# A change to a kernel

A Trainium2 kernel in raw Bass. Each change is traced through the code before it is run; then its result is given, and at the end why.

## The inputs

From the reference program:

~~~python
D_MODEL = 2048
BATCH = 1
SEQ = 1024
DEPTH = 1
D_MIX = D_MODEL
D_HGRN = D_MIX // 2
D_GLA = D_MIX - D_HGRN
HGRN_DK = 128
HGRN_HEADS = D_HGRN // HGRN_DK
HGRN_DV = D_HGRN // HGRN_HEADS
GLA_HEADS = 4
GLA_DK_TOTAL = D_GLA // 2
GLA_DK = GLA_DK_TOTAL // GLA_HEADS
GLA_DV = D_GLA // GLA_HEADS
GLA_GATE_RANK = 16
GLA_GATE_TAU = 16.0
PLE_DIM = 256
CHUNK = 64
EPS = 1e-6
IN_SPLITS = [D_HGRN, D_HGRN, D_HGRN, D_HGRN,
             GLA_DK_TOTAL, GLA_DK_TOTAL, D_GLA, D_GLA,
             GLA_GATE_RANK]
D_IN = sum(IN_SPLITS)
kernel_name = "hgrn2_gla_parallel_heads_ple"
_drawn_inputs = setup_inputs
def setup_inputs(seed: int = 0) -> dict:
    key = jax.random.key(seed)
    ks = jax.random.split(key, 16)
    f32 = jnp.float32
    nrm = lambda k, shape, s: (jax.random.normal(k, shape, f32) * s)
    gain = lambda k, shape: 1.0 + 0.02 * jax.random.normal(k, shape, f32)
    return {
        "x": jax.random.normal(ks[0], (BATCH, SEQ, D_MODEL), f32),
        "p": jax.random.normal(ks[1], (DEPTH, BATCH, SEQ, PLE_DIM), f32),
        "norm_mix_w": gain(ks[2], (DEPTH, D_MODEL)),
        "w_in": nrm(ks[3], (DEPTH, D_MODEL, D_IN), D_MODEL ** -0.5),
        "hgrn_lb": nrm(ks[4], (DEPTH + 1, D_HGRN), 0.1),
        "gla_gate_w2": nrm(ks[5], (DEPTH, GLA_GATE_RANK, GLA_DK_TOTAL), GLA_GATE_RANK ** -0.5),
        "gla_gate_b": nrm(ks[6], (DEPTH, GLA_DK_TOTAL), 0.01),
        "hgrn_norm_w": gain(ks[7], (DEPTH, D_HGRN)),
        "gla_norm_w": gain(ks[8], (DEPTH, D_GLA)),
        "w_out": nrm(ks[9], (DEPTH, D_MIX, D_MODEL), D_MIX ** -0.5),
        "ple_proj": nrm(ks[10], (DEPTH, PLE_DIM, D_MODEL), PLE_DIM ** -0.5),
        "ple_norm_w": gain(ks[11], (DEPTH, D_MODEL)),
        "ple_gate_norm_w": gain(ks[12], (DEPTH, D_MODEL)),
        "ple_gate_w": nrm(ks[13], (DEPTH, D_MODEL, D_MODEL), D_MODEL ** -0.5),
        "ple_gate_b": nrm(ks[14], (DEPTH, D_MODEL), 0.01),
        "final_norm_w": gain(ks[15], (D_MODEL,)),
    }
def setup_inputs(seed=0):
    import zlib
    import numpy as np
    out = dict(_drawn_inputs(seed))
    spreads = {}
    factors = {'norm_mix_w': 3.28,
     'hgrn_lb': 8.0,
     'gla_gate_b': 30.002,
     'hgrn_norm_w': 86.989,
     'gla_norm_w': 91.462,
     'ple_norm_w': 200.0,
     'ple_gate_norm_w': 64.0,
     'ple_gate_b': 200.0,
     'final_norm_w': 20.712}
    for name, (base, spread) in spreads.items():
        noise = np.random.default_rng([zlib.crc32(name.encode()), seed]).standard_normal(out[name].shape)
        drawn = base * np.exp(spread * noise) if base else spread * noise
        out[name] = __import__('jax').numpy.asarray(drawn.astype(out[name].dtype))
    for name, factor in factors.items():
        out[name] = (out[name] * factor).astype(out[name].dtype)
    return out
~~~

## The kernel

This version passes the check below. Parts that the changes do not touch are left out, as marked.

~~~python
from contextlib import ExitStack
import numpy as np
import concourse.bass as bass
from concourse import mybir
F32 = mybir.dt.float32
F32R = mybir.dt.float32r
U8 = mybir.dt.uint8
ALU = mybir.AluOpType
ACT = mybir.ActivationFunctionType
AX = mybir.AxisListType
P = 128
SEQ, D = 1024, 2048
KT = D // P
HALVES = 2
TH = SEQ // HALVES
C = 128
NC_ = TH // C
LEVELS = 7
NH, NG = 8, 4
HEADS = NH + NG
PLE = 256
RANK = 16
EPS = 1e-6
# ... lines 24 to 27 left out
TOKEN_TILES = 6
SLABS_H, SLABS_G = 4, 6
I_SLABS = NH * SLABS_H + NG * SLABS_G
E_SLABS, E_TILES = 2, HALVES * KT
OUT_SLABS = 28
GATE_SLABS = OUT_SLABS
# ... lines 34 to 37 left out
S_OUT = E_SLABS + HALVES * I_SLABS
S_GATE = S_OUT + OUT_SLABS
HK = KT // 2
# ... lines 41 to 55 left out
G_TILES = [gate_tile(n, j) + (n, j) for n in range(GATE_SLABS) for j in range(2) if gate_tile(n, j)]
G_NO = {(n, j): q for q, (h, c, n, j) in enumerate(G_TILES)}
TOKEN_FIRST = HK
def part_done(n, j=1):
    return tile_done(t_of(S_OUT)) + 2 * n + j
def gate_done(n, j=1):
    return part_done(OUT_SLABS + n, j)
# ... lines 63 to 70 left out
        return (HK if a in (22, 20) else 0) + k
# ... lines 72 to 78 left out
def slab_columns():
# ... lines 80 to 84 left out
    cols = []
# ... lines 86 to 93 left out
class Steps:
    def __init__(self, eng, sem, spacer):
        self.eng, self.sem, self.n, self.spacer = eng, sem, 0, spacer
    def mark(self, ins):
        ins.then_inc(self.sem, 1)
        self.n += 1
    def wait(self):
        if self.n:
            self.eng.wait_ge(self.sem, self.n)
# ... lines 103 to 111 left out
def build(nc, x_feat, p, slabs, w_glr, w2, vec, lb_rows, masks, restart, ident_d, out, e_scratch, y_scratch, w_sums, t_sums, h_kept, h_signed, e_ready):
    with ExitStack() as ctx:
# ... lines 114 to 117 left out
        act_hi = sb("act_hi", [P, KT, TH], F32R)
        act_lo = sb("act_lo", [P, KT, TH], F32R)
        feat = sb("feat", [P, KT, TH])
        w_hi = [sb(f"w_hi{i}", [P, 2, 1024], F32R) for i in range(2)]
        w_lo = [sb(f"w_lo{i}", [P, 2, 1024], F32R) for i in range(2)]
        w_raw = [sb(f"w_raw{j}", [P, 1024]) for j in range(2)]
        work = sb("work", [P, 22, TH])
# ... lines 125 to 138 left out
        ident = sb("ident", [P, P])
        ones = sb("ones", [P, P])
# ... lines 141 to 171 left out
        mask_f32 = work[:, 17:21, :].rearrange("p n t -> p (n t)")[:, 0:LEVELS * TH // 2]
        glr_raw = work[:, 17:21, :].rearrange("p n t -> p (n t)")[:, 4 * TH - KT * RANK:]
# ... lines 174 to 179 left out
        r_h = [glr_t, state_h[:, 0:TH]]
        f_r = [glr_t]
        e_in = [unit(16), unit(19), unit(18)]
        e_back = [unit(20), unit(21), unit(18), r_e0[:, :]]
        t_in = [restart_sb[:, :], glr_t, unit(16), unit(19)] + [feat[:, 4 + u, :] for u in range(4)]
        gate_t = [state_g[:, TH:2 * TH], x_lv2[:, :], state_h[:, TH:2 * TH]]
        sq = [unit(17), unit(21)]
        h_in = [glr_r[:, :].bitcast(F32), None, unit(20)]
        def tile(h, c):
            return (feat if h == 0 else work)[:, bass.ds(c, 1), :].rearrange("p o n -> p (o n)")
        def gate_at(h, c):
            return ((feat, work)[h] if h == c // HK else (work, feat)[h])[:, c if h == c // HK else (c + HK) % KT, :]
# ... lines 192 to 194 left out
        h_in[1] = glr_all[:, 0:TH].bitcast(F32)
        early = [e_in, [unit(17), unit(20), unit(21)]]
# ... lines 197 to 200 left out
        g_vec = vecs[:, 32 + 3 * HEADS:32 + 3 * HEADS + 3 * KT]
# ... lines 202 to 209 left out
        o_ss, o_var, o_r, o_tmp = small[:, 36:40], small[:, 40:44], small[:, 44:48], small[:, 48:52]
        def bank(name):
            return ctx.enter_context(nc.psum_tensor(name, [P, 512], F32))
        acc = [bank("acc0"), bank("acc1")]
        lv_ps = [bank("lv0"), bank("lv1")]
        so_ps = [bank("so0"), bank("so1")]
# ... lines 216 to 229 stand in the diff
        ROWS_X, ROWS_E, ROWS_H, ROWS_F = (1, 2), (3, 4), (5, 6), (7, 8)
        rows_ps = {1: lv_ps[0], 2: lv_ps[1], 3: so_ps[0], 4: so_ps[1], 5: lv_ps[0], 6: lv_ps[1], 7: so_ps[1]}
        const_loaded, glrw_loaded = sem("const_loaded"), sem("glrw_loaded")
        const_ready = sem("const_ready")
        lb_arg, lb_exp = sem("lb_arg"), sem("lb_exp")
        first_loaded = sem("first_loaded")
# ... lines 236 to 239 left out
        w_hi_ready, w_lo_ready = sem("w_hi_ready"), sem("w_lo_ready")
        act_hi_ready, act_lo_ready = sem("act_hi_ready"), sem("act_lo_ready")
# ... lines 242 to 250 left out
        acc_ready = sem("acc_ready")
# ... lines 252 to 283 left out
        rows_ready, rvar_ready, ry0_ready = sem("rows_ready"), sem("rvar_ready"), sem("ry0_ready")
# ... lines 285 to 287 left out
        f_scaled, out_stored = sem("f_scaled"), sem("out_stored")
        tok_ready, tok_factor, tok_scaled = sem("tok_ready"), sem("tok_factor"), sem("tok_scaled")
        diag_ready, fbc_ready = sem("diag_ready"), sem("fbc_ready")
        cols_hi, cols_lo = sem("cols_hi"), sem("cols_lo")
        z_arg, z_sig = sem("z_arg"), sem("z_sig")
        z_sum, z_sq, z_var, z_y0 = sem("z_sum"), sem("z_sq"), sem("z_var"), sem("z_y0")
# ... lines 294 to 314 left out
        LATE_SCALES = range(8, KT)
# ... lines 316 to 322 left out
        out_banks = [acc[0], acc[1], tr_ps, ms_ps]
        out_free = [acc_free[0], acc_free[1], sem("tr_free"), sem("ms_free")]
# ... lines 325 to 332 left out
        def gate_place(n, j):
            return n % 2 * 2 + j
        def gate_turn(n):
            base = 10 if gate_place(n, 0) else OUT_PAIR + WIDE + 10
            return base + n // 2
        def gate_freed(n):
            return tile_free(gate_turn(n))
# ... lines 340 to 346 left out
        def fill_no(a, k):
            return FILL_NO[a] + k + 1
# ... lines 349 to 375 left out
        def _(sp):
            W_OUT = E_SLABS + I_SLABS
# ... lines 378 to 547 left out
            sp.wait_ge(act_lo_ready, fill_no(14, HK - 1))
            for n in range(GATE_SLABS):
# ... lines 550 to 555 left out
                if 1 <= n <= 4:
                    for k in (2 * n - 2, 2 * n - 1):
                        sp.wait_ge(t2_made, k + 1)
                        sp.dma_start(t_sums[7, k], work[:, HK + k, :]).then_inc(t2_stored, 16)
                if n - 1 in EARLY_AT:
                    store_early(n - 1)
                if n + 1 < GATE_SLABS:
# ... lines 563 to 573 left out
                        load_tile(G_NO[n + 1, j])
                if n == 4:
                    sp.wait_ge(copied, 2 * HK * 64)
                    sp.wait_ge(summed, 2 * HK * 64)
                if n + 3 < GATE_SLABS:
                    load_slab(S_GATE + n + 3)
# ... lines 580 to 597 stand in the diff
                              (ls_ready, 1), (o_copied, 1), (y_ready, 1), (masked, 2), (y_stored, 16),
                              (e_added, 1)):
                pool.sem_inc(s, credit)
            for k in range(0, KT, 2):
                pool.wait_ge(x_loaded[k // 4], 16)
                if k >= 8:
                    pool.wait_ge(x_added, k - 7)
                nc.gpsimd.tensor_tensor(x_sq[k % 8], feat[:, k, :], feat[:, k, :], ALU.mult).then_inc(x_even, 1)
# ... lines 606 to 608 left out
            def add_to(dst, src):
                return g.dma_start(dst, src, accum_op=ALU.add, max_dma_last_dim=4096)
            W_OUT = E_SLABS + I_SLABS
            def weight_sums(u, c):
                row, u0, no = W_OUT + u * KT, 4 * u, u * HK + c
                a11, a12, a21, a22 = slabs[row + c, 0], slabs[row + c, 1], slabs[row + HK + c, 0], slabs[row + HK + c, 1]
                s1, s2, s3, s4 = (w_sums[u0 + i, c] for i in range(4))
# ... lines 616 to 636 left out
            T1, T2, T3, T4 = (t_sums[u] for u in range(4))
            for c in range(0, HK, 2):
                pool.wait_ge(y_stored, (HEADS + c + 1) * 16 + 32)
                b11, b12n = flat(y_scratch[0], c, 2), flat(y_scratch[1], c, 2)
                g.dma_start(flat(T1, c, 2), b11).then_inc(t_copied, 16)
                g.dma_start(flat(T3, c, 2), b12n).then_inc(t_copied, 16)
                pool.wait_ge(t_copied, c * 16 + 32)
                add_to(flat(T1, c, 2), b12n).then_inc(t_summed, 16)
# ... lines 645 to 647 left out
            for c in range(0, HK, 2):
                g.dma_start(flat(T2, c, 2), flat(T1, c, 2)).then_inc(t_copied, 16)
            n_copied += HK // 2 * 16
            pool.wait_ge(t_copied, n_copied)
            def load_t(a, k):
                src = {10: T1, 11: T2, 12: T3, 13: T4, 14: y_scratch[1, HK:KT]}[a]
                u = t_place(a, k)
                if a > 10:
                    pool.wait_ge(act_lo_ready, FILL_NO[a] + k + 1 - T_BUFS + (2 if a == 11 and k < 2 else 0))
# ... lines 657 to 714 left out
        def _(pe):
            def passes(ps, lhs_hi, lhs_lo, rhs_hi, rhs_lo, start, stop):
                nc.tensor.matmul(ps, lhs_lo, rhs_hi, start=start, stop=False)
                nc.tensor.matmul(ps, lhs_hi, rhs_lo, start=False, stop=False)
                return nc.tensor.matmul(ps, lhs_hi, rhs_hi, start=False, stop=stop)
            def slab(g, par, pair, hooks=None, fill=None, frees=False, turned=False):
                hooks = hooks or {}
                pe.wait_ge(acc_free[par], pair + 1)
                for step in range(KT):
# ... lines 724 to 730 left out
                    cols = slice((k % 8) * P, (k % 8 + 1) * P)
# ... lines 732 to 786 left out
            def state_update(R, nb, h):
                pe.wait_ge(ktpos_ready, R + 1)
                pe.wait_ge(o_copied, R + 1)
                for c in range(NC_ - h):
                    last = nc.tensor.matmul(so_view(nb, c), kt_pos[:, c * P:(c + 1) * P],
                                            v_pos[:, c * nb * P:(c + 1) * nb * P], start=True, stop=True)
                last.then_inc(su_ready, 1)
            def level(R, l):
# ... lines 795 to 797 left out
                for c in range(2):
                    queries = x_lv[l % 3][:, 2 * C:4 * C].rearrange("p (b n) -> p b n", b=2)
                    scores = lv_ps[l % 2][:, 0:2 * C].rearrange("p (b n) -> p b n", b=2)
                    last = nc.tensor.matmul(scores[:, :, c * half:(c + 1) * half], x_lv[l % 3][:, c * C:(c + 1) * C],
                                            queries[:, :, c * half:(c + 1) * half], start=True, stop=True)
                last.then_inc(lv_ready, 1)
            def readout(R, nb, h):
# ... lines 805 to 807 left out
                for c in range(NC_):
                    nc.tensor.matmul(so_view(nb, c), attn[:, c * C:(c + 1) * C],
                                     v_pos[:, c * nb * P:(c + 1) * nb * P], start=True, stop=h == 0 and c == 0)
                    if h or c:
                        last = nc.tensor.matmul(so_view(nb, c), qb[:, c * C:(c + 1) * C],
                                                s_in_t[:, c * nb * P:(c + 1) * nb * P], start=False, stop=True)
                last.then_inc(o_ready, 1)
            def o_transpose(R, nb, logit_no=None, glr_half=None):
# ... lines 816 to 820 left out
                for vb in range(nb):
                    for c in range(NC_):
                        last = nc.tensor.transpose((tr_ps, ms_ps)[vb][:, c * P:(c + 1) * P],
# ... lines 824 to 832 left out
            def glr_product(h):
# ... lines 834 to 836 left out
                for k in range(KT):
                    nc.tensor.matmul(ms_ps[:, :], glr_all[:, k * 2 * RANK:k * 2 * RANK + P], act_lo[:, k, :], start=(k == 0), stop=False)
                    last = nc.tensor.matmul(ms_ps[:, :], glr_all[:, k * 2 * RANK:k * 2 * RANK + P], act_hi[:, k, :], start=False, stop=(k == KT - 1))
# ... lines 840 to 851 left out
            def hgrn_iteration(h, n, rec_nb, first=False):
                r0 = h * HEADS + n
                R = r0 - 1
                hooks = [{}, {}, {}, {}]
                if rec_nb:
                    rec_h = 0 if first else h
                    hooks = rec_hooks(R, rec_nb, rec_h) + [{1: lambda: readout(R, rec_nb, rec_h)}]
# ... lines 859 to 864 left out
                for j in range(SLABS_H):
                    slab(n * SLABS_H + (s_in(h) + j), j % 2, n * 2 + (pair + j // 2), hooks[j],
                         fill=h if first and j == 0 else None)
            def gla_iteration(h, m, rec_nb, frees=False):
                r0 = h * HEADS + (m + NH)
                R = r0 - 1
                hooks = rec_hooks(R, rec_nb, h) + [
# ... lines 872 to 877 left out
                for j in range(SLABS_G):
                    slab(m * SLABS_G + (s_in(h) + NH * SLABS_H + j), j % 2, m * 3 + (pair + j // 2), hooks[j],
                         frees=frees and j == SLABS_G - 1, turned=frees and h == 1 and j == SLABS_G - 1)
            pe.wait_ge(const_ready, 1)
            for _ in range(20):
                nc.tensor.matmul(tr_ps[:, 0:P], ones[:, :], ones[:, :], start=True, stop=True)
            for t in range(E_TILES):
                es, e, h = t // KT, t % KT // 2, t % 2
                pe.wait_ge(acc_free[h], t // 2 + 1)
                cols = slice(e * P, (e + 1) * P)
                for k in range(2):
# ... lines 889 to 891 left out
                    elif t % KT == 0 or (t == 4 and k == 1):
                        pe.wait_ge(w_hi_ready, es * 2 + (k + 1))
                        pe.wait_ge(w_lo_ready, es * 2 + (k + 3))
# ... lines 895 to 898 left out
                    last = passes(acc[h][:, :], w_hi[es][:, k, cols], w_lo[es][:, k, cols],
                                  act_hi[:, a, :], act_lo[:, a, :], k == 0, k == 1)
                last.then_inc(acc_ready, 1)
# ... lines 902 to 914 left out
            out_hooks = {n: last_head[n] for n in range(6)}
            out_hooks[20] = {2: lambda: row_sums(ROWS_E[0], e_added, KT + 1, e_sum[0])}
            out_hooks[26] = {2: lambda: row_sums(ROWS_H[0], h_added, 24, h_sum[0])}
            out_hooks[24] = {2: lambda: row_sums(ROWS_E[1], e_added, 2 * KT + 1, e_sum[1])}
            for n in range(OUT_SLABS):
                out_parts(n, out_hooks.get(n, {}))
            def gate_parts(n, hooks):
# ... lines 922 to 986 stand in the diff
            A = nc.scalar.activation
            act.preload_act_table_set("natural_log_exp_and_others")
            def split_weights(g, par, js=(0, 1)):
                if not isinstance(g, int):
                    act.wait_ge(acc_ready, tile_done(t_of(g - 2)))
                elif g >= 4:
                    act.wait_ge(acc_ready, slab_done(g - 2))
                elif g >= 2:
                    act.wait_ge(acc_ready, tile_done((g - 2) * KT + KT - 1))
                for j in js:
                    act.wait_ge(raw_loaded[j], g * 16 + 16)
                    nc.scalar.copy(w_hi[par][:, j, :], w_raw[j][:, :]).then_inc(w_hi_ready, 1)
            def softplus(no, src, ready_sem, ready_val, bias=None):
                act.wait_ge(ready_sem, ready_val)
                act.wait_ge(ls_ready, no + 1)
                st.mark(A(t1, src, ACT.Abs) if bias is None else A(t1, src, ACT.Abs, bias=bias))
                st.wait()
                st.mark(A(t1, t1, ACT.Exp, scale=-1.0))
                st.wait()
                A(t1, t1, ACT.Ln, bias=1.0).then_inc(sp_ready, 1)
            def sigmoid(no):
                act.wait_ge(ls_ready, no + 2)
                A(t2, t2, ACT.Exp).then_inc(sig_ready, 1)
            def row_rsqrt(no, dst, tmp):
                act.wait_ge(rvar_ready, no)
                st.mark(A(tmp, rows_ps[no][:, :], ACT.Ln))
                st.wait()
                A(dst, tmp, ACT.Exp, scale=-0.5).then_inc(ry0_ready, 1)
            def fill_high(a, k):
                if a == 0:
                    if k == E_SPLIT:
                        act.wait_ge(acc_ready, tile_done(E_TILES - 1))
                    act.wait_ge(xn_ready, k + 1)
                elif a in GROUPS:
                    if k == 0:
                        act.wait_ge(acc_ready, part_done(4 * (a - 9) - 1))
                    act.wait_ge(t_in_loaded[t_place(a, k)], t_turn(a, k) * 16 + 16)
                elif a in GATE_GROUPS:
                    if k == 0:
                        act.wait_ge(acc_ready, gate_done({21: 3, 22: 7, 23: 11, 20: 15, 24: 19}[a]))
# ... lines 1027 to 1031 left out
                elif a == 4:
                    act.wait_ge(hs_ready, (k if k < HK else HK + k) + 1)
                    if k < HK:
                        act.wait_ge(acc_ready, part_done(OUT_SLABS - 5))
                    else:
                        if k < KT - 2:
                            act.wait_ge(act_free, 14 + ((k - HK) // 2 + 1))
                        else:
                            act.wait_ge(acc_ready, part_done(OUT_SLABS - 1))
                else:
                    if k < KT - 2:
                        act.wait_ge(act_free, {1: 0, 2: 7}[a] + (k // 2 + 1))
                    else:
                        act.wait_ge(acc_ready, slab_done({1: s_in(1), 2: S_OUT}[a] - 1))
# ... lines 1046 to 1049 left out
                place, src, scale = act_place(a, k), fill_src(a, k), fill_scale(a, k)
# ... lines 1051 to 1073 left out
            def v_copy(R, nb):
                act.wait_ge(vtr_ready, R + 1)
                v = v_pos[:, 0:NC_ * nb * P].rearrange("p (c b n) -> p c b n", b=nb, n=P)
                for vb in range(nb):
                    ins = nc.scalar.copy(v[:, :, vb, :], (tr_ps, ms_ps)[vb][:, :].rearrange("p (c n) -> p c n", n=P))
# ... lines 1079 to 1084 left out
            def o_squares(R, nb):
                act.wait_ge(o_copied, R + 2)
                for c in range(NC_):
                    ins = A(junk[:, c * nb * P:(c + 1) * nb * P], on_pos[:, c * nb * P:(c + 1) * nb * P],
# ... lines 1089 to 1356 left out
            def part_copy(n, j):
                c = 2 * GATE_PARTS[n][1] + j
                act.wait_ge(acc_ready, gate_done(n, j))
                at = gate_place(n, j)
                act.wait_ge(*tile_stored(KT + c))
                act.wait_ge(act_lo_ready, fill_no(4, HK + c))
                dst = feat[:, HK + c, :]
                nc.scalar.copy(dst, out_banks[at][:, :]).then_inc(out_free[at], 1)
            def g_sigmoid(q):
                h, c = G_TILES[q][0:2]
                act.wait_ge(logit_at, q + 1)
                A(gate_at(h, c), gate_at(h, c), ACT.Sigmoid, bias=g_vec[:, 3 * c:3 * c + 1]).then_inc(sig_ready, 1)
            def g_square(q):
# ... lines 1370 to 1378 left out
                A(sq[q % 2], gate_at(h, c), ACT.Square).then_inc(g2_sq, 1)
                if h == 1 and TOKEN_FIRST <= c < TOKEN_FIRST + N_TOK:
                    A(gate_at(h, c), gate_at(h, c), ACT.Copy, scale=g_vec[:, 3 * c + 2:3 * c + 3]).then_inc(fw_ready, 1)
            for n in range(GATE_SLABS):
                before = [G_NO[n - 1, j] for j in range(2)] if (n - 1, 0) in G_NO else []
                if n + 1 < GATE_SLABS and n:
# ... lines 1385 to 1387 left out
                if n + 1 < GATE_SLABS and n:
# ... lines 1389 to 1394 left out
                if n in (2, 22):
                    act.preload_act_table_set("natural_log_exp_and_others")
                    if n == 2:
                        row_rsqrt(ROWS_H[1], r_h[1], h_sum[1])
                    else:
                        row_rsqrt(ROWS_F[0], f_r[0], g_sum[0])
# ... lines 1401 to 1404 left out
                    for j in range(2):
                        part_copy(n, j)
                if (n, 0) in G_NO and n < GATE_SLABS - 1:
                    g_sigmoid(G_NO[n, 0])
                if before:
                    g_square(before[0])
# ... lines 1411 to 1452 stand in the diff
            st = Steps(vec_e, vec_steps, lambda: v.memset(vec_dummy[:, :], 0.0))
            def newton(r, y0, var, tmp):
                st.mark(v.tensor_tensor(tmp, y0, y0, ALU.mult))
                st.wait()
                st.mark(v.tensor_tensor(tmp, tmp, var, ALU.mult))
                st.wait()
                st.mark(v.tensor_scalar(tmp, tmp, -0.5, 1.5, ALU.mult, ALU.add))
                st.wait()
                return v.tensor_tensor(r, y0, tmp, ALU.mult)
            def low_weights(g, par, js=(0, 1)):
                for j in js:
                    vec_e.wait_ge(w_hi_ready, g * 2 + (j + 1))
                    v.tensor_tensor(w_lo[par][:, j, :], w_raw[j][:, :], w_hi[par][:, j, :].bitcast(F32),
                                    ALU.subtract).then_inc(w_lo_ready, 1)
            def row_factors(no, dst, total):
                vec_e.wait_ge(rows_ready, no)
                v.tensor_scalar(rows_ps[no][:, :], rows_ps[no][:, :], 1.0 / D, EPS, ALU.mult, ALU.add).then_inc(rvar_ready, 1)
                vec_e.wait_ge(ry0_ready, no)
                st.mark(newton(dst, dst, rows_ps[no][:, :], total))
                st.wait()
            def fill_low(a, k):
                vec_e.wait_ge(act_hi_ready, fill_no(a, k))
                place, src, scale = act_place(a, k), fill_src(a, k), fill_scale(a, k)
                if scale is None:
                    v.tensor_tensor(act_lo[:, place, :], src, act_hi[:, place, :].bitcast(F32), ALU.subtract
                                    ).then_inc(act_lo_ready, 1)
                else:
                    v.scalar_tensor_tensor(out=act_lo[:, place, :], in0=src, scalar=scale,
                                           in1=act_hi[:, place, :].bitcast(F32), op0=ALU.mult, op1=ALU.subtract
                                           ).then_inc(act_lo_ready, 1)
            def x_add(no, src):
                vec_e.wait_ge(x_squared, no + (1 - KT // 2))
                v.tensor_tensor(sq_sum[:, :], sq_sum[:, :], src, ALU.add).then_inc(x_added, 1)
                vec_e.wait_ge(x_added, no + 1)
            def x_scale(k, r):
                x = feat[:, bass.ds(k, 1), :].rearrange("p o n -> p (o n)")
                v.tensor_tensor(x, x, r, ALU.mult).then_inc(xn_ready, 1)
            def log_sigmoid(no, src):
                vec_e.wait_ge(sp_ready, no + 1)
                st.wait()
                v.scalar_tensor_tensor(out=t2, in0=src, scalar=0.0, in1=t1, op0=ALU.min, op1=ALU.subtract
                                       ).then_inc(ls_ready, 1)
            def silu(sig, dst, src, scale, par):
                vec_e.wait_ge(sig_ready, sig + 1)
                v.scalar_tensor_tensor(out=dst, in0=src, scalar=scale, in1=t2, op0=ALU.mult, op1=ALU.mult
                                       ).then_inc(acc_free[par], 1)
            def rec_begin(R):
                st.wait()
                v.tensor_tensor(kt.rearrange("p (b c n) -> p b c n", b=2, n=C), chunk_last(b_t, C),
                                b_t.rearrange("p (b c n) -> p b c n", b=2, n=C), ALU.subtract).then_inc(kt_arg, 1)
# ... lines 1503 to 1527 left out
            def state_chain(R, nb, state, h):
# ... lines 1529 to 1533 left out
                for c in range(NC_ - h):
# ... lines 1535 to 1537 left out
                    if h or c:
                        ins = v.scalar_tensor_tensor(out=dst, in0=s_in_t[:, c * w:(c + 1) * w], scalar=e_last[:, c:c + 1],
                                                     in1=ps, op0=ALU.mult, op1=ALU.add)
                    else:
                        ins = v.tensor_copy(dst, ps)
                    st.mark(ins) if c < NC_ - 1 - h else ins.then_inc(s_ready, 1)
            def o_copy(R, nb):
# ... lines 1545 to 1548 left out
                for c in range(NC_):
                    ps = so_ps[(c * nb) // NC_][:, (c * nb) % NC_ * P:((c * nb) % NC_ + nb) * P]
                    ins = v.scalar_tensor_tensor(out=on_pos[:, c * w:(c + 1) * w], in0=v_pos[:, c * w:(c + 1) * w],
                                                 scalar=diag[:, c:c + 1], in1=ps, op0=ALU.mult, op1=ALU.add)
                    st.mark(ins) if c < NC_ - 1 else ins.then_inc(o_copied, 1)
            def o_norm(R, nb):
# ... lines 1555 to 1560 left out
                for c in range(NC_):
                    ins = v.tensor_scalar(on_pos[:, c * w:(c + 1) * w], on_pos[:, c * w:(c + 1) * w],
                                          o_r[:, c:c + 1], None, ALU.mult)
                    st.mark(ins) if c < NC_ - 1 else ins.then_inc(on_ready, 1)
            def y_out(R, nb):
                norm_col = 2 if nb == 1 else 1
                vec_e.wait_ge(ontr_ready, R + 1)
                for vb in range(nb):
                    ins = v.scalar_tensor_tensor(out=y_tiles[:, vb * TH:(vb + 1) * TH], in0=(tr_ps, ms_ps)[vb][:, :],
# ... lines 1570 to 1933 left out
            def g_part(n, j):
                what, i = GATE_PARTS[n]
                c = 2 * i + j
                at = gate_place(n, j)
# ... lines 1938 to 1991 left out
            def g_sum_up(q):
                h, c = G_TILES[q][0:2]
                vec_e.wait_ge(sig_ready, SIG_GATE + q + 1)
                st.wait()
                if q in BY_DMA:
                    v.tensor_tensor(gate_at(h, c), e_in[q % 3], gate_at(h, c), ALU.mult).then_inc(g2_sum, 1)
                    return
                st.mark(v.tensor_tensor(e_in[q % 3], e_in[q % 3], gate_at(h, c), ALU.mult))
                st.wait()
                v.tensor_tensor(gate_at(h, c), h_in[q % 3], e_in[q % 3], ALU.add).then_inc(g2_sum, 1)
            def g_add(q):
                h = G_TILES[q][0]
                vec_e.wait_ge(g2_sq, q + 1)
                v.tensor_tensor(g_sum[h], g_sum[h], sq[q % 2], ALU.add).then_inc(g2_ready, 1)
                vec_e.wait_ge(g2_ready, q + 1)
            def f_scale(n):
                v.scalar_tensor_tensor(out=gate_at(0, n), in0=gate_at(0, n), scalar=g_vec[:, 3 * n + 2:3 * n + 3], in1=f_r[0],
                                       op0=ALU.mult, op1=ALU.mult).then_inc(f_scaled, 1)
            LAST = len(G_TILES) - 1
            for n in range(GATE_SLABS):
                before = [G_NO[n - 1, j] for j in range(2)] if (n - 1, 0) in G_NO else []
                if n + 1 < GATE_SLABS and n:
# ... lines 2014 to 2016 left out
                if n + 1 < GATE_SLABS and n:
# ... lines 2018 to 2020 left out
                if n == 2:
                    row_factors(ROWS_H[1], r_h[1], h_sum[1])
                    st.mark(v.memset(g_sum[1], 0.0))
                    st.wait()
                elif n == 22:
                    row_factors(ROWS_F[0], f_r[0], g_sum[0])
# ... lines 2027 to 2031 left out
                if n < GATE_SLABS - 1:
# ... lines 2033 to 2041 left out
                    for u in SCALES_AT.get(n, ()):
                        f_scale(u)
                    g_part(n, 1)
                    if (n, 1) in G_NO:
                        g_logits(n, 1)
                        g_embed(G_NO[n, 1])
# ... lines 2048 to 2113 stand in the diff
    for l in range(LEVELS):
        s = 1 << l
        u = np.arange(C // 2)[None, :]
        same = j // (2 * s) == u // s
        out[:, l, 0, :, :] = (same & (j % (2 * s) < s))[:, None, :]
        out[:, l, 1, :, :] = (same & (j % (2 * s) >= s))[:, None, :]
    return out.reshape(C, LEVELS * 2 * C)
def kernel(**inputs):
# ... lines 2122 to 2138 left out
    g_vec = np.stack([by_tile(a["ple_gate_b"][0]), by_tile(a["ple_norm_w"][0]), by_tile(a["final_norm_w"])], axis=2)
    vec = np.concatenate([by_tile(a["norm_mix_w"][0]), by_tile(a["ple_gate_norm_w"][0]),
                          head_vec.reshape(P, -1), g_vec.reshape(P, -1), np.zeros((P, KT), np.float32)], axis=1)
    restart = np.ones((P, TH), np.float32)
    restart[:, 0:2 * C:C] = 0.0
    restart[:, 3 * C - 1::C] = 0.0
    x_kept = in_positions(a["x"].reshape(HALVES, TH, D))
    arrays = {
# ... lines 2147 to 2155 left out
        "ident": np.eye(P, dtype=np.float32),
# ... lines 2157 to 2164 left out
    t_sums = nc.dram_tensor("t_sums", (8, KT // 2, P, TH), F32, kind="Internal").ap()
# ... lines 2166 to 2171 left out
    by_token = made[1, TOKEN_FIRST:TOKEN_FIRST + TOKEN_TILES]
    made[1, TOKEN_FIRST:TOKEN_FIRST + TOKEN_TILES] = by_token.reshape(TOKEN_TILES, P, NC_, P).transpose(0, 3, 2, 1).reshape(TOKEN_TILES, P, TH)
    return in_positions(made.transpose(0, 3, 1, 2).reshape(HALVES, TH, D)).reshape(1, SEQ, D)
~~~

## The check

Each version is built for the chip and then run in the instruction-level simulator with its race detector on. The run must end, and the outputs must be finite and agree with the reference within bounds. A version can fail by a data race, a semaphore race, a deadlock, NaN or inf, wrong values, a read of memory that it has not written, or a refusal by the build. The simulator fills memory that was never written with NaN and refuses most reads of bytes that still belong to an earlier tile.

## Change 1, to the kernel above

~~~diff
--- before.py
+++ after.py
@@ -216,14 +216,11 @@
         tr_ps, ms_ps = bank("tr"), bank("ms")
         N_TOK = TOKEN_TILES
         f_var, f_tok, f_tmp = small[:, 40:44], small[:, 44:48], small[:, 48:52]
-        PART = TH // 2
         z_g, z_2, z_1 = [x_lv2[:, :], state_h[:, TH:2 * TH]], [r_e0[:, :], state_g[:, TH:2 * TH]], [unit(17), unit(21)]
-        z_ps = [[tr_ps[:, 0:PART], ms_ps[:, 0:PART]], [acc[0][:, 0:PART], acc[1][:, 0:PART]]]
-        z_rows = [[so_ps[u][:, part:part + 1] for u in range(2)] for part in range(2)]
+        z_ps = [tr_ps[:, :], ms_ps[:, :]]
+        z_rows = [t[:, 0:1] for t in lv_ps + so_ps]
         f_diag = sq_sum[:, :]
         Z_ORDER = list(range(TOKEN_FIRST + N_TOK, KT)) + list(range(TOKEN_FIRST))
-        def tokens(part):
-            return slice(part * PART, (part + 1) * PART)
         def tok_block(c):
             pair = (tr_ps, acc[0])[c // 2][:, c % 2 * 2 * P:(c % 2 + 1) * 2 * P]
             return (lv_ps + so_ps)[c][:, :], pair
@@ -580,18 +577,16 @@
             for u in LATE_SCALES:
                 store_out(0, u)
             T0, T1 = TOKEN_FIRST, TOKEN_FIRST + N_TOK
-            for part in range(2):
-                for u in range(0, KT - N_TOK, 2):
-                    n = Z_ORDER[u]
-                    sp.wait_ge(f_scaled, KT + part * (KT - N_TOK) + (u + 2))
-                    at = work[:, n:n + 2, tokens(part)] if n >= HK else feat[:, HK + n:HK + n + 2, tokens(part)]
-                    sp.dma_start(out[1, n:n + 2, :, tokens(part)].rearrange("k p n -> p k n"), at
-                                 ).then_inc(out_stored, 16)
-                for u, (n0, n1) in enumerate(((T0, T0 + 4), (T0 + 4, T1))):
-                    sp.wait_ge(tok_scaled, part * NC_ + 2 * u + 2)
-                    sp.dma_start(out[1, n0:n1, :, tokens(part)].rearrange("k p n -> p k n"), work[:, n0:n1, tokens(part)]
-                                 ).then_inc(out_stored, 16)
-            sp.wait_ge(out_stored, (KT + 2 * (2 + (KT - N_TOK) // 2)) * 16)
+            for u in range(0, KT - N_TOK, 2):
+                n = Z_ORDER[u]
+                sp.wait_ge(f_scaled, KT + (u + 2))
+                at = work[:, n:n + 2, :] if n >= HK else feat[:, HK + n:HK + n + 2, :]
+                sp.dma_start(out[1, n:n + 2].rearrange("k p n -> p k n"), at).then_inc(out_stored, 16)
+                if u in (2, 6):
+                    n0, n1 = ((T0, T0 + 4), (T0 + 4, T1))[u // 4]
+                    sp.wait_ge(tok_scaled, (u // 4 + 1) * NC_)
+                    sp.dma_start(out[1, n0:n1].rearrange("k p n -> p k n"), work[:, n0:n1, :]).then_inc(out_stored, 16)
+            sp.wait_ge(out_stored, (KT + 2 + (KT - N_TOK) // 2) * 16)
         @block.gpsimd
         def _(pool):
             for s, credit in ((w_lo_ready, 2), (acc_ready, 2), (acc_free[0], 1), (acc_free[1], 1), (out_free[2], 1), (out_free[3], 1),
@@ -922,65 +917,52 @@
                 g, par, what = S_GATE + n, n % 2, GATE_PARTS[n][0]
                 place = HK if what in (P2, P7, P5) else 0
                 fill = {0: (4, 0), 4: (4, HK), 8: (21, 0), 12: (22, 0), 16: (23, 0), 20: (20, 0), 24: (24, 0)}.get(n)
-                for part in (range(2) if n == GATE_SLABS - 1 else (None,)):
-                    for j in range(2):
-                        at = gate_place(n, j)
-                        if part == 1:
-                            pe.wait_ge(out_free[j], gate_freed(n - 1))
-                        else:
-                            pe.wait_ge(out_free[at], gate_turn(n) + 1)
-                        pe.wait_ge(w_hi_ready, g * 2 + (j + 1))
-                        pe.wait_ge(w_lo_ready, g * 2 + (j + 3))
-                        to, toks = (out_banks[at][:, :], slice(0, TH)) if part is None else (z_ps[part][j], tokens(part))
-                        for k in range(HK):
-                            if fill is not None and j == 0:
-                                pe.wait_ge(act_hi_ready, fill_no(fill[0], fill[1] + k))
-                                pe.wait_ge(act_lo_ready, fill_no(fill[0], fill[1] + k))
-                            cols = slice(k * P, (k + 1) * P)
-                            last = passes(to, w_hi[par][:, j, cols], w_lo[par][:, j, cols],
-                                          act_hi[:, place + k, toks], act_lo[:, place + k, toks],
-                                          k == 0, k == HK - 1)
-                            if k == HK - 1:
-                                last.then_inc(acc_ready, 1)
-                            if j * HK + k in hooks and part != 0:
-                                hooks[j * HK + k]()
-            def row_products(part):
+                for j in range(2):
+                    at = gate_place(n, j)
+                    pe.wait_ge(out_free[at], gate_turn(n) + 1)
+                    pe.wait_ge(w_hi_ready, g * 2 + (j + 1))
+                    pe.wait_ge(w_lo_ready, g * 2 + (j + 3))
+                    for k in range(HK):
+                        if fill is not None and j == 0:
+                            pe.wait_ge(act_hi_ready, fill_no(fill[0], fill[1] + k))
+                            pe.wait_ge(act_lo_ready, fill_no(fill[0], fill[1] + k))
+                        cols = slice(k * P, (k + 1) * P)
+                        last = passes(out_banks[at][:, :], w_hi[par][:, j, cols], w_lo[par][:, j, cols],
+                                      act_hi[:, place + k, :], act_lo[:, place + k, :], k == 0, k == HK - 1)
+                        if k == HK - 1:
+                            last.then_inc(acc_ready, 1)
+                        if j * HK + k in hooks:
+                            hooks[j * HK + k]()
+            def row_products():
                 def blocks(sq_tile, start=False, stop=False):
-                    for u in range(2):
-                        toks = slice((2 * part + u) * C, (2 * part + u + 1) * C)
-                        last = nc.tensor.matmul(z_rows[part][u], sq_tile[:, toks], ones[:, 0:1], start=start, stop=stop)
+                    for c in range(NC_):
+                        last = nc.tensor.matmul(z_rows[c], sq_tile[:, c * C:(c + 1) * C], ones[:, 0:1], start=start, stop=stop)
                     return last
                 pe.wait_ge(g2_ready, 2 * KT - 2)
                 blocks(g_sum[1], start=True)
-                pe.wait_ge(z_sq, 2 * part + 1)
+                pe.wait_ge(z_sq, 1)
                 blocks(z_1[0])
-                pe.wait_ge(z_sq, 2 * part + 2)
+                pe.wait_ge(z_sq, 2)
                 blocks(z_1[1], stop=True).then_inc(rows_ready, 1)
             gate_hooks = {1: {4: lambda: row_sums(ROWS_H[1], h_added, 2 * KT, h_sum[1])},
                           21: {10: lambda: row_sums(ROWS_F[0], g2_ready, KT, g_sum[0])}}
             for n in range(GATE_SLABS):
                 gate_parts(n, gate_hooks.get(n, {}))
-            def by_token(part):
+            def by_token():
                 pe.wait_ge(fw_ready, N_TOK)
-                pe.wait_ge(z_arg, 2 * part + 2)
-                for c in range(2 * part, 2 * part + 2):
-                    for n in range(N_TOK):
-                        to = tok_block(c)[n // 4][:, n % 4 * P:(n % 4 + 1) * P]
-                        last = nc.tensor.transpose(to, gate_at(1, TOKEN_FIRST + n)[:, c * C:(c + 1) * C], ident[:, :])
-                last.then_inc(tok_ready, 1)
-            def factors(part):
-                pe.wait_ge(diag_ready, part + 1)
-                pe.wait_ge(z_arg, 2 * part + 2)
                 for u in range(2):
-                    c = 2 * part + u
-                    last = nc.tensor.matmul(z_ps[part][1][:, u * C:(u + 1) * C], ones[:, :], f_diag[:, c * C:(c + 1) * C], start=True, stop=True)
-                last.then_inc(fbc_ready, 1)
-            row_products(0)
-            factors(0)
-            row_products(1)
-            by_token(0)
-            factors(1)
-            by_token(1)
+                    for c in range(NC_):
+                        for n in range(4 * u, (4, N_TOK)[u]):
+                            to = tok_block(c)[n // 4][:, n % 4 * P:(n % 4 + 1) * P]
+                            last = nc.tensor.transpose(to, gate_at(1, TOKEN_FIRST + n)[:, c * C:(c + 1) * C], ident[:, :])
+                        last.then_inc(tok_ready, 1)
+            def factors():
+                pe.wait_ge(diag_ready, 1)
+                pe.wait_ge(z_arg, 2)
+                nc.tensor.matmul(z_ps[1], ones[:, :], f_diag, start=True, stop=True).then_inc(fbc_ready, 1)
+            row_products()
+            factors()
+            by_token()
         @block.scalar
         def _(act):
             st = Steps(act, act_steps, lambda: nc.scalar.copy(act_dummy[:, :], vecs[:, 0:1]))
@@ -1411,42 +1393,34 @@
                 if n == GATE_SLABS - 1:
                     g_square(before[1])
                 st.fresh()
-            def z_sigmoid(part, j):
+            def z_sigmoid(j):
                 bias = g_vec[:, 3 * (HK - 2 + j):3 * (HK - 2 + j) + 1]
-                act.wait_ge(z_arg, 2 * part + j + 1)
-                A(z_2[j][:, tokens(part)], z_g[j][:, tokens(part)], ACT.Sigmoid, bias=bias).then_inc(z_sig, 1)
-            def z_square(part, j):
-                act.wait_ge(z_sum, 2 * part + j + 1)
+                act.wait_ge(z_arg, j + 1)
+                A(z_2[j], z_g[j], ACT.Sigmoid, bias=bias).then_inc(z_sig, 1)
+            def z_square(j):
+                act.wait_ge(z_sum, j + 1)
                 act.wait_ge(g2_ready, 2 * KT - 2)
-                A(z_1[j][:, tokens(part)], gate_at(1, HK - 2 + j)[:, tokens(part)], ACT.Square).then_inc(z_sq, 1)
-            def z_rsqrt(part):
-                cols = slice(2 * part, 2 * part + 2)
-                act.wait_ge(z_var, part + 1)
-                st.mark(A(f_tmp[:, cols], f_var[:, cols], ACT.Ln))
-                st.wait()
-                A(f_tok[:, cols], f_tmp[:, cols], ACT.Exp, scale=-0.5).then_inc(z_y0, 1)
-            def z_token(part, u):
+                A(z_1[j], gate_at(1, HK - 2 + j), ACT.Square).then_inc(z_sq, 1)
+            def z_rsqrt():
+                act.wait_ge(z_var, 1)
+                st.mark(A(f_tmp, f_var, ACT.Ln))
+                st.wait()
+                A(f_tok, f_tmp, ACT.Exp, scale=-0.5).then_inc(z_y0, 1)
+            def z_token(u):
                 n0, n1 = ((TOKEN_FIRST, TOKEN_FIRST + 4), (TOKEN_FIRST + 4, TOKEN_FIRST + N_TOK))[u]
-                act.wait_ge(tok_ready, part + 1)
-                act.wait_ge(tok_factor, part + 1)
-                for c in range(2 * part, 2 * part + 2):
+                act.wait_ge(tok_factor, 1)
+                for c in range(NC_):
+                    act.wait_ge(tok_ready, u * NC_ + c + 1)
                     A(work[:, n0:n1, c * C:(c + 1) * C], tok_block(c)[u].rearrange("p (k n) -> p k n", n=C), ACT.Copy,
                       scale=f_tok[:, c:c + 1]).then_inc(tok_scaled, 1)
-            z_sigmoid(0, 0)
-            z_sigmoid(0, 1)
-            z_square(0, 0)
-            z_square(0, 1)
-            z_sigmoid(1, 0)
-            z_sigmoid(1, 1)
+            z_sigmoid(0)
+            z_square(0)
+            z_sigmoid(1)
             act.preload_act_table_set("natural_log_exp_and_others")
-            z_rsqrt(0)
-            z_square(1, 0)
-            z_square(1, 1)
-            z_rsqrt(1)
-            z_token(0, 0)
-            z_token(0, 1)
-            z_token(1, 0)
-            z_token(1, 1)
+            z_square(1)
+            z_rsqrt()
+            z_token(0)
+            z_token(1)
         @block.vector
         def _(vec_e):
             v = nc.vector
@@ -2048,66 +2022,57 @@
                     if before and (n, 0) not in G_NO:
                         g_add(before[0])
                     st.fresh()
-            def z_product(part, j):
+            def z_product(j):
                 c = HK - 2 + j
-                x = feat[:, HK + c, tokens(part)]
-                vec_e.wait_ge(acc_ready, gate_done(GATE_SLABS - 1, 0) + 2 * part + j)
+                x = feat[:, HK + c, :]
+                vec_e.wait_ge(acc_ready, gate_done(GATE_SLABS - 1, j))
                 vec_e.wait_ge(out_free[gate_place(GATE_SLABS - 5, j)], gate_freed(GATE_SLABS - 5))
-                st.mark(v.tensor_tensor(x, x, z_ps[part][j], ALU.add))
-                st.wait()
-                v.tensor_tensor(z_g[j][:, tokens(part)], x, r_h[1][:, tokens(part)], ALU.mult).then_inc(z_arg, 1)
-            def z_gate(part, j):
-                c, q, cols = HK - 2 + j, LAST - 1 + j, tokens(part)
-                vec_e.wait_ge(z_sig, 2 * part + j + 1)
-                st.mark(v.tensor_tensor(z_2[j][:, cols], e_in[q % 3][:, cols], z_2[j][:, cols], ALU.mult))
-                st.wait()
-                v.tensor_tensor(gate_at(1, c)[:, cols], h_in[q % 3][:, cols], z_2[j][:, cols], ALU.add).then_inc(z_sum, 1)
-            def z_variance(part):
-                lo = 2 * part
-                vec_e.wait_ge(rows_ready, ROWS_F[1] + part)
-                st.mark(v.tensor_scalar(f_var[:, lo:lo + 1], z_rows[part][0], 1.0 / D, EPS, ALU.mult, ALU.add))
-                v.tensor_scalar(f_var[:, lo + 1:lo + 2], z_rows[part][1], 1.0 / D, EPS, ALU.mult, ALU.add).then_inc(z_var, 1)
-            def z_factor(part):
-                lo = slice(2 * part, 2 * part + 2)
-                vec_e.wait_ge(z_y0, part + 1)
-                newton(f_tok[:, lo], f_tok[:, lo], f_var[:, lo], f_tmp[:, lo]).then_inc(tok_factor, 1)
-                vec_e.wait_ge(tok_factor, part + 1)
-                st.mark(v.tensor_scalar(f_diag[:, 2 * part * C:(2 * part + 1) * C], ident[:, :], f_tok[:, 2 * part:2 * part + 1],
-                                        None, ALU.mult))
-                v.tensor_scalar(f_diag[:, (2 * part + 1) * C:(2 * part + 2) * C], ident[:, :], f_tok[:, 2 * part + 1:2 * part + 2],
-                                None, ALU.mult).then_inc(diag_ready, 1)
-            def z_scale(part, u0, u1):
-                vec_e.wait_ge(fbc_ready, part + 1)
-                vec_e.wait_ge(z_sum, 2 * part + 2)
-                for n in Z_ORDER[u0:u1]:
-                    t = gate_at(1, n)[:, tokens(part)]
-                    v.scalar_tensor_tensor(out=t, in0=t, scalar=g_vec[:, 3 * n + 2:3 * n + 3], in1=z_ps[part][1],
+                st.mark(v.tensor_tensor(x, x, z_ps[j], ALU.add))
+                st.wait()
+                v.tensor_tensor(z_g[j], x, r_h[1], ALU.mult).then_inc(z_arg, 1)
+            def z_gate(j):
+                c, q = HK - 2 + j, LAST - 1 + j
+                vec_e.wait_ge(z_sig, j + 1)
+                st.wait()
+                st.mark(v.tensor_tensor(z_2[j], e_in[q % 3], z_2[j], ALU.mult))
+                st.wait()
+                v.tensor_tensor(gate_at(1, c), h_in[q % 3], z_2[j], ALU.add).then_inc(z_sum, 1)
+            def z_variance():
+                vec_e.wait_ge(rows_ready, ROWS_F[1])
+                for c in range(NC_):
+                    ins = v.tensor_scalar(f_var[:, c:c + 1], z_rows[c], 1.0 / D, EPS, ALU.mult, ALU.add)
+                    ins.then_inc(z_var, 1) if c == NC_ - 1 else st.mark(ins)
+            def z_factor():
+                vec_e.wait_ge(z_y0, 1)
+                newton(f_tok, f_tok, f_var, f_tmp).then_inc(tok_factor, 1)
+                vec_e.wait_ge(tok_factor, 1)
+                for c in range(NC_):
+                    ins = v.tensor_scalar(f_diag[:, c * C:(c + 1) * C], ident[:, :], f_tok[:, c:c + 1], None, ALU.mult)
+                    ins.then_inc(diag_ready, 1) if c == NC_ - 1 else st.mark(ins)
+            def z_scale():
+                vec_e.wait_ge(fbc_ready, 1)
+                vec_e.wait_ge(z_sum, 2)
+                for n in Z_ORDER[0:KT - N_TOK]:
+                    t = gate_at(1, n)
+                    v.scalar_tensor_tensor(out=t, in0=t, scalar=g_vec[:, 3 * n + 2:3 * n + 3], in1=z_ps[1],
                                            op0=ALU.mult, op1=ALU.mult).then_inc(f_scaled, 1)
-            z_product(0, 0)
-            z_product(0, 1)
+            z_product(0)
             g_embed(LAST - 1)
             g_add(LAST - 3)
             g_add(LAST - 2)
-            st.wait()
-            z_gate(0, 0)
+            z_gate(0)
             g_embed(LAST)
-            st.wait()
-            z_gate(0, 1)
-            z_product(1, 0)
-            z_product(1, 1)
             for u in LATE_SCALES[0:2]:
                 f_scale(u)
-            z_variance(0)
-            z_factor(0)
-            z_gate(1, 0)
-            z_gate(1, 1)
-            for u in LATE_SCALES[2:]:
+            z_product(1)
+            for u in LATE_SCALES[2:3]:
                 f_scale(u)
-            z_scale(0, 0, 4)
-            z_variance(1)
-            z_factor(1)
-            z_scale(0, 4, KT - N_TOK)
-            z_scale(1, 0, KT - N_TOK)
+            z_gate(1)
+            for u in LATE_SCALES[3:]:
+                f_scale(u)
+            z_variance()
+            z_factor()
+            z_scale()
 def level_masks():
     j = np.arange(C)[:, None]
     out = np.zeros((C, LEVELS, 2, 2, C // 2), np.float32)
~~~

### Trace

1. The diff, in order.
- Constants: `PART` and `tokens` go. `z_ps` becomes the whole `tr_ps` and `ms_ps` banks. `z_rows` becomes column 0 of lv0, lv1, so0, so1. `tok_block` is unchanged.
- SP: five pair stores and two token stores replace two half-width rounds, with new `f_scaled`, `tok_scaled` and `out_stored` counts.
- PE: slab 27 runs at full width. `row_products`, `factors` and `by_token` lose `part`. `tok_ready` is now raised once per (u, c).
- ACT: two sigmoids, two squares, one rsqrt, and `z_token(u)` over four chunks.
- DVE: the `z_*` helpers go to full width in a new order.

2. Slab 27. `gate_place(27, j)` is 27%2*2+j, so 2 and 3, which are tr and ms. The passes write `out_banks[at][:, :]`, the same banks as `z_ps[j]`. `acc_ready` rises once per j, and `z_product(j)` waits `gate_done(GATE_SLABS - 1, j)`, the base plus 2*55+j. While DVE reads tr for j=0, PE writes ms, another bank. The removed wait `out_free[j], gate_freed(n - 1)` protected the second part's writes into acc0 and acc1, and slab 27 no longer writes those. acc0 is written later by `by_token`, which is taken up in step 7.

3. Can DVE, ACT and PE block each other?
- DVE: `z_product(0)` makes z_arg 1, then come g_embed(30), g_add(28), g_add(29). `z_gate(0)` needs z_sig 1.
- ACT: `z_sigmoid(0)` needs only z_arg 1. `z_square(0)` needs z_sum 1 and g2_ready 30, both of which DVE reaches without further ACT work, since g_square(28) and g_square(29) are in ACT's earlier loop.
- DVE then reaches `z_product(1)` (z_arg 2), ACT makes z_sig 2, `z_gate(1)` makes z_sum 2, and ACT makes z_sq 2.
- PE raises rows_ready to 8, DVE z_var, ACT z_y0, DVE tok_factor and diag_ready, PE fbc_ready.
No cycle appears.

4. Is reused scratch still live? `z_1` is units 17 and 21, the same tiles as `sq`. `z_square` waits `g2_ready, 2 * KT - 2` = 30, which is g_add(29), after g_add(28): the last readers of the two. `z_2[0]` is written after z_arg 1 and `z_2[1]` after z_arg 2, as early as before at most. `z_gate` has `st.wait()` inside, so marked g_embed work is complete. `gate_at(1, 6)` is feat[14] and `gate_at(1, 7)` is feat[15], the same tiles as `x`. Each is rewritten only after its z_arg and z_sig. The body of g_embed is left out.

5. Row sums. `blocks` opens four groups, now in four different banks. Each `start=True` clears only its own bank's bits, so the two later additions accumulate. Earlier row results in lv1 (row 6) and so1 (row 7) were consumed by DVE at n=2 and n=22, before g2_ready 30. DVE reads the four columns after rows_ready 8. It marks three reads and raises z_var on the fourth. VectorE's queue is strict FIFO. The later DVE read of f_var follows z_y0, which follows z_var, so the fourth column is complete for newton.

6. Factors. `f_diag` is `sq_sum`. It is written after tok_factor, when rows_ready has already shown that PE read the sum tile, so an alias with `g_sum[1]` would do no harm. PE waits diag_ready 1 and z_arg 2 and writes ms, which `z_product(1)` has finished reading. `z_ps[1]` is then read under fbc_ready 1. The fp32 output of 512 columns fills exactly one bank.

7. `by_token`, first accesses. It follows `factors` on PE, so diag_ready implies that `z_variance` has read lv and so. z_arg 2 implies that tr has been read. acc0's slab 26 readers lie in the loops that DVE and ACT finish before z_arg and z_y0. For u=0, chunk c fills lv0, lv1, so0, so1 in turn, and tok_ready reaches 1, 2, 3, 4. ACT reading chunk 0 in lv0 while PE writes chunk 1 in lv1 uses different banks. ACT overwrites work[8:12] at chunk c only after all four transposes of that chunk have read it.

8. `by_token`, u=1. n is 4 and 5, and the target is `(tr_ps, acc[0])[c // 2][:, c % 2 * 2 * P:...]`. Chunk 0 goes to tr columns 0 to 255, then tok_ready 5. Chunk 1 goes to tr columns 256 to 511, then tok_ready 6. Chunks 2 and 3 share acc0 in the same way, with counts 7 and 8.
ACT in `z_token(1)` waits `tok_ready, u * NC_ + c + 1`, which is 5 at c=0, and reads tr columns 0 to 255 on all partitions. What keeps PE's chunk 1 transposes off tr at that time? Nothing in `by_token` waits after `fw_ready`, and ACT does not wait for 6. The bytes are disjoint, but bank and quadrants are the same. The Trainium skill's PSUM page says that a TensorE write with a ScalarE read in one bank × quadrant collides even at disjoint columns, and that the guard must be by bank. The pair at c=2 (count 7, acc0) has the same gap.

9. Could ACT's earlier work hide it? ACT must first finish four copies of 512 elements, by the ScalarE page's rate roughly 0.6 µs each. PE needs four fp32 transposes per chunk for u=0 and two for u=1, and the Trainium skill does not say their rate here. If PE is quick, it leaves tr before ACT arrives. If PE takes longer per chunk than ACT, ACT sits at count 5 and reads while chunk 1 is being written. No semaphore decides it. In the old code ACT waited `tok_ready, part + 1`, raised after both chunks of tr, and the second part used acc0, so each bank was complete before its reader.

10. Stores. u=0..8 gives five pair stores. The waits are f_scaled 18, 20, 22, 24, 26, and `z_scale` raises ten after the sixteen `f_scale` calls. LATE_SCALES splits as two, one and the rest, all eight. Z_ORDER is 14, 15, 0 to 7. Tiles 14 and 15 are in work[14:16], and 0 to 7 in feat[8:16], as `at` picks. At u=2 tok_scaled 4 covers tiles 8 to 11. At u=6 tok_scaled 8 covers 12 and 13. The total is KT+2+5 = 23 stores. These counts agree.

11. Weighing. Values, counts, lifetimes and waits close. What stands is step 8: PE writing the second half of tr (and of acc0) while ACT reads the first half, with no ordering by bank. The forecast is a PSUM bank conflict, classed as a data race. It is moderated because the touched columns are disjoint and an overlap in time is possible rather than certain.

Verdict before the run: it fails with a data race (chance of passing: 44 in 100).

### Result

The version failed with a data race.

~~~text
PsumBankConflict: PSUM bank conflict (core 0): Activation READ(tr) and the earlier PE WRITE(tr) both use PSUM bank 6, partitions 0-31, and nothing orders them: the earlier instruction is PE instruction #9438 and engine Activation is only synchronized with PE instructions through #9436.
Prior Instruction I-9708 :  PE Matmult out=[dt.float32@tr_set+384:[[512, 128], [1, 128]]] in=[dt.float32@ident_set:[[128, 128], [1, 128]], dt.float32@work_set+6784:[[11264, 128], [1, 128]]] start_tensor_calc=True stop_tensor_calc=True is_transpose=True tile_size=(128, 128) tile_position=(0, 0)  update:S[tok_ready]++1
Current Instruction I-12501 : ACT Activation wait:S[tok_ready]>=5 out=[dt.float32@work_set+6144:[[11264, 128], [512, 2], [1, 128]]] in=[dt.float32@tr_set:[[512, 128], [1, 256]], 0, dt.float32@small_set+44:[[64, 128], [1, 1]], 0] func=ActivationFunctionType.Copy  update:S[tok_scaled]++1
~~~

## Trying a fix

Step 8 found it: the Activation read of tr columns 0 to 255 passes at `tok_ready` 5, synchronized through PE #9436, while PE #9438 transposes chunk 1 into `tr_set+384`. The u=1 waits must cover each bank's pair: 6 for tr, 8 for acc0, which has the same slip.

~~~diff
--- before.py
+++ after.py
@@ -1411,5 +1411,5 @@
                 act.wait_ge(tok_factor, 1)
                 for c in range(NC_):
-                    act.wait_ge(tok_ready, u * NC_ + c + 1)
+                    act.wait_ge(tok_ready, u * NC_ + (c | u) + 1)
                     A(work[:, n0:n1, c * C:(c + 1) * C], tok_block(c)[u].rearrange("p (k n) -> p k n", n=C), ACT.Copy,
                       scale=f_tok[:, c:c + 1]).then_inc(tok_scaled, 1)
~~~

For u=0, `c | u` leaves the waits at 1, 2, 3, 4, one per bank. For u=1 they become 6, 6, 8, 8, so tr and acc0 are each complete before Activation reads them. PE reaches 8 without waiting for `tok_scaled`, so no deadlock arises. No store count or lifetime changes. The remaining risk is a later fault in the last copies or stores, which the stop hid; steps 7 and 10 speak against one. Chance of passing: 91 in 100.

The patched version passed the check.

The patched version passes, so the run confirms order on tr and on acc0 and shows no later fault in the copies or stores; it was not run on a chip. The patch cures the fault. It gives up only the overlap of the first copy from each shared bank with the transposes of the chunk that follows; the four u=0 copies keep their per-chunk waits.

## Why change 1 failed

The deciding rule is the Trainium skill's PSUM rule: guard by bank × quadrant, not by address. Before the change one increment of `tok_ready` followed both chunks of a part, so each shared bank was whole before ACT read it.

A chip is exposed too: the same page measures TensorE writes against ScalarE reads in one bank and quadrant raising `PSUM_COLLISION`, with wrong reads. Whether the two overlap on a given execute was not run.

The trace in hindsight. The forecast was right, and step 8 decided it. Step 9 left open whether timing could hide the overlap; the result settles this for the check, which objects to the missing order, while timing on a chip stays open. The acc0 gap that step 8 named was not reported on its own, since the run stopped at tr; the patched version orders both banks. Step 11 softened the forecast because the columns are disjoint, which by the rule in step 8 does not separate the two accesses. Step 4 is wrong that `z_2` is written as early as before at most: the second half of `z_2[0]` was written after `z_arg` 3 before the change and is written after `z_arg` 1 now. Step 4 also left the body of `g_embed` unread, and step 7 rested partly on loops that are left out; the patched version, which differs only in the wait, showed no fault there.

To carry over. When a coarse semaphore is split into one increment per chunk, map each count to the PSUM bank its chunk fills; where two chunks share a bank and quadrant, the other engine's first read must wait for the last write into that bank, or the later write must wait for that read.
